# A change to a kernel

A Trainium2 kernel in raw Bass. Each change is traced through the code before it is run; then its result is given, and at the end why.

## The inputs

From the reference program:

~~~python
D_MODEL = 1024
BATCH = 1
SEQ = 512
DEPTH = 2
GRID_W = 64
CTX_LEN = 256
HEAD_DIM = 64
GROUP_W = D_MODEL // 4
A_HEADS = GROUP_W // HEAD_DIM
A_KV = A_HEADS // 2
B_HEADS = GROUP_W // HEAD_DIM
B_KV = B_HEADS // 2
F_CH = 64
F_GROUPS = GROUP_W // F_CH
R_HEADS = GROUP_W // HEAD_DIM
MIX_W = 4 * GROUP_W
Q_BLOCK = 128
WINDOW = 128
RET_CHUNK = 128
ROPE_THETA = 10000.0
FF_DIM = -(-8 * D_MODEL // (3 * 256)) * 256
ALPHA = (2.0 * DEPTH) ** 0.25
BETA = (8.0 * DEPTH) ** -0.25
NORM_EPS = 1e-6
NEG_INF = -1e30
F32 = jnp.float32
SPLITS = (A_HEADS * HEAD_DIM, A_KV * HEAD_DIM, A_KV * HEAD_DIM,
          B_HEADS * HEAD_DIM, B_KV * HEAD_DIM, B_KV * HEAD_DIM,
          F_GROUPS * F_CH,
          GROUP_W, GROUP_W, GROUP_W, GROUP_W)
SPLIT_IDX = tuple(int(i) for i in np.cumsum(SPLITS)[:-1])
IN_W = sum(SPLITS)
kernel_name = 'hybrid_parallel_group_dit_block'
_drawn_inputs = setup_inputs
def setup_inputs(seed: int = 0) -> dict:
    key = jax.random.key(seed)
    ks = jax.random.split(key, 20)
    D = D_MODEL
    def nrm(k, shape, s):
        return jax.random.normal(k, shape, F32) * s
    gamma0 = 1.0 - 2.0 ** (-5.0 - jnp.arange(R_HEADS, dtype=F32))
    decay_logit = jnp.log(gamma0 / (1.0 - gamma0))
    return {
        'x': nrm(ks[0], (BATCH, SEQ, D), 1.0),
        'c': nrm(ks[1], (BATCH, D), 1.0),
        'ctx': nrm(ks[2], (BATCH, CTX_LEN, D), 1.0),
        'c_ctx': nrm(ks[3], (D,), 1.0),
        'w_mod': nrm(ks[4], (DEPTH, D, 6 * D), 0.5 * D ** -0.5),
        'b_mod': nrm(ks[5], (DEPTH, 6 * D), 0.02),
        'w_in': nrm(ks[6], (DEPTH, D, IN_W), D ** -0.5),
        'a_q_norm': 1.0 + nrm(ks[7], (DEPTH, HEAD_DIM), 0.02),
        'a_k_norm': 1.0 + nrm(ks[8], (DEPTH, HEAD_DIM), 0.02),
        'b_sink': nrm(ks[9], (DEPTH, B_HEADS), 0.5),
        'f_mix': nrm(ks[10], (DEPTH, F_GROUPS, F_CH, F_CH), F_CH ** -0.5),
        'r_decay': decay_logit[None, None, :] + nrm(ks[11], (DEPTH, 2, R_HEADS), 0.05),
        'r_gn_w': 1.0 + nrm(ks[12], (DEPTH, GROUP_W), 0.02),
        'w_out': nrm(ks[13], (DEPTH, MIX_W, D), BETA * MIX_W ** -0.5),
        'ln1_w': 1.0 + nrm(ks[14], (DEPTH, D), 0.02),
        'ln1_b': nrm(ks[15], (DEPTH, D), 0.02),
        'w_gate_up': nrm(ks[16], (DEPTH, D, 2 * FF_DIM), D ** -0.5),
        'w_down': nrm(ks[17], (DEPTH, FF_DIM, D), BETA * FF_DIM ** -0.5),
        'ln2_w': 1.0 + nrm(ks[18], (DEPTH, D), 0.02),
        'ln2_b': nrm(ks[19], (DEPTH, D), 0.02),
    }
def setup_inputs(seed=0):
    import zlib
    import numpy as np
    out = dict(_drawn_inputs(seed))
    spreads = {}
    factors = {'ctx': 3.921,
     'c_ctx': 2.954,
     'b_mod': 5.306,
     'a_q_norm': 33.922,
     'a_k_norm': 29.09,
     'b_sink': 25.64,
     'r_gn_w': 51.831}
    for name, (base, spread) in spreads.items():
        noise = np.random.default_rng([zlib.crc32(name.encode()), seed]).standard_normal(out[name].shape)
        drawn = base * np.exp(spread * noise) if base else spread * noise
        out[name] = __import__('jax').numpy.asarray(drawn.astype(out[name].dtype))
    for name, factor in factors.items():
        out[name] = (out[name] * factor).astype(out[name].dtype)
    return out
~~~

## The kernel

This version passes the check below. Parts that the changes do not touch are left out, as marked.

~~~python
from contextlib import ExitStack
import numpy as np
import concourse.bass as bass
from concourse import mybir
ALU = mybir.AluOpType
ACT = mybir.ActivationFunctionType
F32 = mybir.dt.float32
R32 = mybir.dt.float32r
AX = mybir.AxisListType.X
P = 128
D = 1024
DEPTH = 2
CTX, SEQ = 256, 512
TOK = CTX + SEQ
NT = TOK // P
CT = CTX // P
HD = 64
# ... lines 18 to 20 left out
KC = D // P
GRID_W = 64
ALPHA = (2.0 * DEPTH) ** 0.25
# ... lines 24 to 31 left out
def plan():
    order = [(0, "modA")]
    for l in range(DEPTH):
        order += [(l, "win"), (l, "modB")]
        if l + 1 < DEPTH:
# ... lines 37 to 51 left out
def tables():
# ... lines 53 to 64 left out
    for name, a in (("rope_grid", grid), ("rope_seq", seq)):
        t[name] = a.reshape(SEQ // P, P, 2, HD).transpose(1, 0, 2, 3).astype(f)
# ... lines 67 to 69 left out
    a = 2 * np.pi * (np.outer(np.arange(HD), np.arange(HD)) % HD) / HD
    ch = np.zeros((P, 2, P))
    for g in range(2):
        s = slice(g * HD, g * HD + HD)
        ch[s, 0, s] = np.cos(a) / np.sqrt(HD)
        ch[s, 1, s] = -np.sin(a) / np.sqrt(HD)
    t["chan"] = ch.astype(f)
    for name, n in (("dft_lat", SEQ), ("dft_ctx", CTX)):
# ... lines 78 to 82 left out
def build(nc, x, c, ctx_in, c_ctx, w_mod, b_mod, w_in, a_q_norm, a_k_norm, b_sink, f_mix, r_decay,
          r_gn_w, w_out, ln1_w, ln1_b, w_gate_up, w_down, ln2_w, ln2_b, out):
    tab = {k: nc.inline_tensor(v, name="tab_" + k)[tuple(slice(None) for _ in v.shape)] for k, v in tables().items()}
    stack = ExitStack()
    with stack:
        base = (nc.sbuf_base + 63) // 64 * 64
        at = [base]
        def place(name, shape, dt=F32, offset=None):
            size = int(np.prod(shape[1:])) * 4
            if offset is None:
                offset = at[0]
                at[0] += (size + 31) // 32 * 32
# ... lines 95 to 100 stand in the diff
        stage = place("stage", [P, 2, 2048])
        ring_hi = place("ring_hi", [P, RING, 512], R32)
        ring_lo = place("ring_lo", [P, RING, 512], R32)
        PR = at[0]
        at[0] += 62720
        BR = at[0]
        at[0] += 16384
        qk_attn = {"A": place("qk_A", [P, 3, TOK], offset=PR), "B": place("qk_B", [P, 3, TOK], offset=PR + 12288)}
        v_attn = {"A": place("v_A", [P, NT, P], offset=PR + 9216), "B": place("v_B", [P, NT, P], offset=PR + 21504)}
        q_ret = place("q_ret", [P, 2, TOK], offset=PR + 24576)
        k_ret = place("k_ret", [P, 2, TOK], offset=PR + 30720)
        v_ret = place("v_ret", [P, NT, 256], offset=PR + 36864)
        gate_ret = place("gate_ret", [P, NT, 256], offset=PR + 43008)
        u_four = place("u_four", [P, 2, TOK], offset=PR + 49152)
        post = place("post", [P, 2, 512], offset=PR + 55296)
        rope_grid = place("rope_grid", [P, 4, 2, HD], offset=PR + 60160)
# ... lines 117 to 119 left out
        probs = place("probs", [P, 3, TOK], offset=BR)
        probs_T = place("probs_T", [P, 2, TOK], offset=BR + 9216)
        o_attn = place("o_attn", [P, 2, 256], offset=PR + 55296)
        delta = place("delta", [P, 1152], offset=PR + 55296)
        ctx_part = place("ctx_part", [P, 640], offset=PR + 60160)
        strip = place("strip", [P, 2, 896], offset=BR)
        strip_ctx = place("strip_ctx", [P, 2, 640], offset=BR + 7168)
        decayed = place("decayed", [P, 2, 512], offset=BR + 12288)
        dft_lat = place("dft_lat", [P, 4, 2, 512], offset=PR)
        o_ret = place("o_ret", [P, NT, 256], offset=PR + 16384)
        g_mat = place("g_mat", [P, 2, 256], offset=PR + 22528)
        dft_ctx = place("dft_ctx", [P, 2, 2, 256], offset=PR + 24576)
        chan = place("chan", [P, 2, P], offset=PR + 28672)
        mix_bd = place("mix_bd", [P, 2, P], offset=PR + 29696)
        y_ret = place("y_ret", [P, 2, 256], offset=PR + 30720)
        gn_w = place("gn_w", [P, 256], offset=PR + 32768)
        four_ab = place("four_ab", [P, NT, 512], offset=BR)
        hid = place("hid", [P, HALF, TOK], offset=PR)
        silu_g = place("silu_g", [P, 2, TOK], offset=PR + 33792)
        hs_hi = place("hs_hi", [P, 3, TOK], R32, offset=PR + 39936)
        hs_lo = place("hs_lo", [P, 3, TOK], R32, offset=PR + 49152)
        xn = place("xn", [P, 2, D], offset=PR + 39936)
        hbuf = place("hbuf", [P, 2, D], offset=PR + 48128)
        bc = place("bc", [P, 4, D], offset=BR)
        mod_acc_ffn = place("mod_acc_ffn", [P, 2, 2, 512], offset=PR + 39936)
        mod_tmp_ffn = place("mod_tmp_ffn", [P, 512], offset=PR + 48128)
        ident = place("ident", [P, P])
        rope_seq = place("rope_seq", [P, 4, 2, HD])
        padded = place("padded", [P, 4, P], offset=at[0] - 2048)
        mask = place("mask", [P, 2, P])
        mod_row = place("mod_row", [3, 2, 512])
        qk_w = place("qk_w", [P, 2, HD])
        st = place("st", [P, NT, 34])
        c_row = place("c_row", [2 * KC, P], offset=PR)
        c_silu = place("c_silu", [P, 2, KC])
        mod_col = place("mod_col", [P, 4, KC, 2])
# ... lines 156 to 173 left out
        assert at[0] <= nc.sbuf_usable_end, at[0]
        ps = stack.enter_context(nc.psum_tensor("ps", [P, 8, 512], F32))
        sems = {}
        def sem(*name):
            key = "_".join(str(n) for n in name)
            if key not in sems:
                sems[key] = stack.enter_context(nc.semaphore(key))
            return sems[key]
# ... lines 182 to 190 left out
        def tiles_of(l):
            return ALL if l < DEPTH - 1 else LAT
        def block_tiles(l, b):
            return tiles_of(l) if b in (2, 4) else ALL
        def pre_count(l, b, n):
            return sum(len(block_tiles(l, a)) for a in range(b)) + n + 1
        def unit_wait(e, u):
            e.wait_ge(unit_in[u % 2], 16 * UNITS[u][4])
        def unit_release_wait(e, u):
            _, n, slots, mods, _ = UNITS[u]
            if n:
                e.wait_ge(w_ready, slots)
            else:
                (l, seg), i = UNITS[u][0], (u - UNIT0[UNITS[u][0]])
                if (l, seg, i // 2) in FILL_NO:
                    item, k = (l, seg, i // 2), 4 * (i % 2 + 1)
                    e.wait_ge(mod_partial, KC * FILL_NO[item] + k)
                    if not on_vector(item):
                        e.wait_ge(mod_product, KC * POOL_NO[item] + k)
# ... lines 210 to 256 left out
        def ret_items(l):
            items = []
            for h in range(4):
                items += [(h, s, True) for s in ALL]
                if l < DEPTH - 1:
                    items += [(h, s, False) for s in range(CT)]
            return items
        def attn_fill(l):
            return [(l, "modB", i) for i in range(4)] + [(l + 1, "modA", i) for i in range(2 if l + 1 < DEPTH else 0)]
        def ret_fill(l):
            return [(l + 1, "modA", i) for i in range(2, 4 if l + 1 < DEPTH else 2)] + [(l, "modG", i) for i in range(2)]
        def ffn_fill(l):
            return [(l, "modC", i) for i in range(2)]
        FILL_NO = {item: n for n, item in enumerate(i for l in range(DEPTH)
# ... lines 271 to 273 left out
        POOL_NO = {item: n for n, item in enumerate(i for i in FILL_NO if not on_vector(i))}
# ... lines 275 to 279 left out
        NORMS = [("pre", 0)] + [(l, w) for l in range(DEPTH) for w in (1, 2)]
        def signals(name, l):
            if isinstance(l, tuple):
                if name == "scale_plus_1":
                    return 1
                if name == "h_half":
                    return 0 if l == (DEPTH - 1, 2) else NT if l[0] == "pre" else 2
                if l[0] == "pre":
                    return 0 if name in ("var1", "sd1") else NT
                return len(tiles_of(l[0]))
            nt, blocks = len(tiles_of(l)), [len(block_tiles(l, b)) for b in range(5)]
            n_attn, n_ret, need_ctx = len(attn_items(l)), len(ret_items(l)), l < DEPTH - 1
            return {
                "win_acc": sum(blocks) - 5, "wout_acc": 2 * (nt - 1), "dn_acc": 4 * (nt - 1),
                "pre_ready": sum(blocks), "post_ready": sum(blocks[:4]), "qk_T": sum(blocks[:4]),
                "qk_read": sum(blocks[:4]), "ssq_ready": NT, "rms_sd": NT, "qkw_in": 32 if l == 0 else 64,
# ... lines 296 to 302 stand in the diff
                "ab_done": nt, "ab_ready": nt, "gvar": nt, "gsd": nt, "y_ret_ready": nt, "y_T": nt, "y_hi": nt,
                "y_lo": nt, "four_done": 4 if need_ctx else 2, "four_hi": 4 if need_ctx else 2,
                "four_lo": 4 if need_ctx else 2, "norm_in": 64, "silu_ready": 2 * HALF, "hid_ready": 2 * HALF,
                "hid_hi": 4 * HALF, "hid_split": 4 * HALF, "wout_read": 2 * nt, "dn_read": 4 * nt,
            }[name]
        def need(e, name, l, n):
            before = NORMS[:NORMS.index(l)] if isinstance(l, tuple) else range(l)
            e.wait_ge(sem(name), n + sum(signals(name, k) for k in before))
        block = stack.enter_context(nc.Block())
        @block.sync
        def _(sp):
# ... lines 314 to 317 left out
            def rows(w, k0, n, c0, width):
# ... lines 319 to 322 left out
            for l, seg in ORDER:
                u0 = UNIT0[(l, seg)]
                if seg in MOD_BLOCKS:
                    for i, b in enumerate(MOD_BLOCKS[seg]):
# ... lines 327 to 330 left out
                        for h in range(2):
                            send(u0 + 2 * i + h, rows(w_mod[l], 4 * h, 4, b * 512, 512))
                elif seg == "win":
                    for b in range(4):
                        for h in range(2):
                            send(u0 + 2 * b + h, rows(w_in[l], 4 * h, 4, b * 512, 512))
                    send(u0 + 8, rows(w_in[l], 0, 8, 2048, 256))
                elif seg == "wout":
                    for i in range(4):
                        send(u0 + i, rows(w_out[l], 4 * (i % 2), 4, (i // 2) * 512, 512))
                elif seg[:2] == "gu":
                    f0 = HALF * int(seg[2])
                    dst = [stage[:, q, :].rearrange("p (k g c) -> p k g c", k=KC, g=2) for q in range(2)]
# ... lines 344 to 355 left out
                else:
                    f0 = HALF * int(seg[2])
                    for i in range(6):
                        k0 = f0 + 4 * (i % 3)
                        send(u0 + i, rows(w_down[l], k0, SEGMENTS[seg][i], (i // 3) * 512, 512))
            for n, t in enumerate(LAT):
# ... lines 362 to 365 left out
        def _(pool):
            def split(g, par, j, n_hi):
                nc.gpsimd.tensor_scalar(ring_hi[:, g % RING, :], stage[:, par, j * 512:(j + 1) * 512], 1.0, 0.0,
                                        ALU.mult, ALU.add).then_inc(w_hi, 1)
# ... lines 370 to 372 left out
            def mod_terms(item, k):
                l, seg, i = item
                u, n = UNIT0[(l, seg)] + 2 * i + k // 4, POOL_NO[item]
                if k % 4 == 0:
                    unit_wait(pool, u)
                if k == 0 and FILL_NO[item] >= 2:
                    pool.wait_ge(mod_summed, FILL_NO[item] - 1)
                sums, tmp = partial_sums(item)
                acc = sums[:, 1, :]
                nc.gpsimd.tensor_scalar(tmp if k else acc, stage[:, u % 2, (k % 4) * 512:(k % 4 + 1) * 512],
                                        c_silu[:, 1, k:k + 1], 0.0, ALU.mult, ALU.add).then_inc(mod_product, 1)
                pool.wait_ge(mod_product, KC * n + k + 1)
                if k:
                    nc.gpsimd.tensor_tensor(acc, acc, tmp, ALU.add).then_inc(mod_added, 1)
                    pool.wait_ge(mod_added, (KC - 1) * n + k)
            def pads(l):
                items, rets = attn_items(l), ret_items(l)
                need(pool, "qk_read", l, sum(len(block_tiles(l, b)) for b in range(4)))
# ... lines 391 to 396 stand in the diff
                fill = attn_fill(l)
                for i, (g, t, h, _) in enumerate(items):
                    rows = slice((h // 2) * HD, (h // 2) * HD + HD)
                    if i >= 4:
                        need(pool, "scores_ready", l, i - 3)
                    nc.gpsimd.tensor_scalar(padded[rows, h, :], qk_attn[g][rows, h % 2, t * P:(t + 1) * P], 1.0, 0.0,
                                            ALU.mult, ALU.add).then_inc(sem("q_pad"), 1)
                    if i // 8 < len(fill):
                        need(pool, "q_pad", l, i + 1)
# ... lines 406 to 421 stand in the diff
                nc.gpsimd.tensor_tensor(act_lo[:, :, c], hbuf[:, n % 2, :].rearrange("p (k t) -> p k t", k=KC),
                                        act_hi[:, :, c].bitcast(F32), ALU.subtract).then_inc(sem("act_ready"), 1)
            norm_before = {(l, "win"): ("pre", 0) if l == 0 else (l - 1, 2) for l in range(DEPTH)}
            norm_before.update({(l, "gu0"): (l, 1) for l in range(DEPTH)})
            for l, seg in ORDER:
                u0, g0 = UNIT0[(l, seg)], SLOT0[(l, seg)]
                if seg == "wout":
                    pads(l)
                if seg == "modC":
                    need(pool, "hid_ready", l, HALF - 2)
                    for item in ffn_fill(l):
                        if not on_vector(item):
                            for k in range(KC):
                                mod_terms(item, k)
# ... lines 436 to 438 left out
                if (l, seg) in norm_before:
                    key = norm_before[(l, seg)]
                    tiles = tiles_of(key[0]) if key[0] != "pre" else ALL
                    lows = [(key, n, t) for n, t in enumerate(tiles)]
# ... lines 443 to 455 left out
        def _(pe):
# ... lines 457 to 460 left out
            def mod_segment(l, seg):
                for i, b in enumerate(MOD_BLOCKS[seg]):
# ... lines 463 to 488 left out
            def mod_sums(item, bank):
                l, seg, i = item
                m = BLOCK0[(l, seg)] + i
                pe.wait_ge(mod_partial, KC * (FILL_NO[item] + 1))
                if not on_vector(item):
                    pe.wait_ge(mod_added, (KC - 1) * (POOL_NO[item] + 1))
# ... lines 495 to 575 left out
            def attention(l):
# ... lines 577 to 579 left out
                def scores(i):
                    g, t, h, keys = items[i]
                    q = padded[:, h, :]
                    kT = qk_attn[g]
                    need(pe, "q_pad", l, i + 1)
# ... lines 585 to 595 left out
                    for r, (c0, k0, m) in enumerate(runs):
# ... lines 597 to 600 left out
                        for a, (kk, which) in enumerate(masks):
# ... lines 602 to 605 left out
                def transpose_probs(i):
                    _, _, _, keys = items[i]
# ... lines 608 to 617 left out
                def values(i):
# ... lines 619 to 625 left out
                    for a, k in enumerate(keys):
                        mm = nc.tensor.matmul(ps[:, 6, 0:HD], probs_T[:, i % 2, a * P:(a + 1) * P],
                                              v_attn[g][:, k, (h // 2) * HD:(h // 2 + 1) * HD],
                                              start=(a == 0), stop=(a == len(keys) - 1))
                    mm.then_inc(sem("values_done"), 1)
                def out_T(q):
                    need(pe, "o_read", l, 4 * q + 4)
                    i, r = divmod(4 * q + 7, 8)
                    if 0 < i <= len(fill):
                        pe.wait_ge(mod_row_ready, BLOCK0[fill[i - 1][:2]] + fill[i - 1][2] + 1)
                        if r == 7:
                            pe.wait_ge(mod_out_read, MOD_OUT[fill[i - 1]][0] + 1)
# ... lines 638 to 640 left out
                fill = attn_fill(l)
                for s in range(total + 5):
# ... lines 643 to 651 left out
                    if q in (2, 4) and 0 < i <= len(fill):
                        need(pe, "o_T_lo", l, (s - 3) // 4)
                        (mod_sums if q == 2 else mod_columns)(fill[i - 1], 7)
            def retention(l):
                items = ret_items(l)
                per = len(items) // 4
                need_ctx = l < DEPTH - 1
                n_t = len(tiles_of(l))
# ... lines 660 to 672 stand in the diff
                    need(pe, "decayed_ready", l, i + 1)
                    first = i % per == 0
                    if first and h >= 2:
                        need(pe, "o_ret_ready", l, h - 1)
                    queries = range(4) if lat else range(2)
                    for a in queries:
                        col = (a if lat else 4 + a) * HD
                        mm = nc.tensor.matmul(ps[:, 2 + h % 2, col:col + HD], decayed[:, i % 2, a * P:(a + 1) * P],
                                              v_ret[:, s, h * HD:(h + 1) * HD], start=(first and a == 0),
                                              stop=(i % per == per - 1 and a == queries[-1]), skip_group_check=True)
                    mm.then_inc(sem("ret_values"), 1)
                fill = ret_fill(l)
                for s in range(len(items) + 2):
# ... lines 686 to 690 left out
                    if q == 1 and 0 < i <= len(fill):
                        mod_sums(fill[i - 1], 5)
                    if q == 3 and 0 < i <= len(fill) and fill[i - 1][1] != "modG":
                        mod_columns(fill[i - 1], 6)
            def fourier(l):
                need_ctx = l < DEPTH - 1
                tiles = tiles_of(l)
                need(pe, "four_in", l, 16 * (7 if need_ctx else 6))
# ... lines 699 to 701 left out
                for ch in range(2):
                    for w in range(2):
                        mm = nc.tensor.matmul(ps[:, 4, ch * 256 + w * P:ch * 256 + (w + 1) * P], chan[:, w, :], mix_bd[:, ch, :],
# ... lines 705 to 707 left out
                for n, t in enumerate(tiles):
# ... lines 709 to 725 left out
                if need_ctx:
                    for ch in range(2):
                        n = 0
                        for t in range(CT):
                            for w in range(2):
                                o = ch * 256 + w * P
                                mm = nc.tensor.matmul(ps[:, ch, 0:CTX], four_ab[:, t, o:o + P], dft_ctx[:, t, w, :],
# ... lines 733 to 735 left out
                for n, t in enumerate(tiles):
# ... lines 737 to 742 left out
            def mix_out(l):
# ... lines 744 to 748 left out
                need(pe, "four_lo", l, 4 if l < DEPTH - 1 else 2)
# ... lines 750 to 847 left out
            nc.tensor.transpose(ps[:, 0, 0:2 * KC], c_row[:, :], ident[0:2 * KC, 0:2 * KC]).then_inc(sem("c_T"), 1)
# ... lines 849 to 855 left out
                need(pe, "pre_ready", l, pre_count(l, 4, len(tiles) - 1))
# ... lines 857 to 874 left out
        def _(act):
# ... lines 876 to 953 left out
            def project(l):
# ... lines 955 to 968 left out
                for b in range(5):
                    if 0 < b < 4:
                        if b == 1:
                            for n, t in enumerate(ALL):
                                need(act, "ssq_ready", l, n + 1)
                                a.activation(rms[:, t, :], ssq[:, t, :], ACT.Sqrt, bias=eps[:, :], scale=1.0 / HD).then_inc(sem("rms_sd"), 1)
# ... lines 975 to 977 left out
                    for n, t in enumerate(tiles):
# ... lines 979 to 995 left out
                        ins.then_inc(sem("pre_ready"), 1)
                for n, t in enumerate(block_tiles(l, 3)):
                    read_T(3, n, t)
            def attention(l):
# ... lines 1000 to 1021 left out
                def out_hi(q):
                    g, t, _, _ = items[4 * q]
# ... lines 1024 to 1027 left out
                fill = attn_fill(l)
                for s in range(total + 5):
# ... lines 1030 to 1036 left out
                    if q in (2, 4) and 0 < i <= len(fill):
                        (mod_rows if q == 2 else mod_columns)(fill[i - 1], 7)
            def retention(l):
                items = ret_items(l)
                per = len(items) // 4
                need_ctx = l < DEPTH - 1
                need(act, "lg_in", l, 16)
                a.activation(lg_raw[:, :], lg_raw[:, :], ACT.Exp, scale=-1.0).then_inc(sem("lg_exp"), 1)
                need(act, "lg_exp", l, 1)
                a.activation(lg_raw[:, :], lg_raw[:, :], ACT.Ln, bias=1.0).then_inc(sem("lg_ln"), 1)
# ... lines 1047 to 1056 left out
                def head_out(h):
                    need(act, "ret_values", l, per * (h + 1))
                    src = ps[:, 2 + h % 2, :].rearrange("p (t v) -> p t v", v=HD)
                    if need_ctx:
                        a.activation(o_ret[:, 0:CT, h * HD:(h + 1) * HD], src[:, 4:6, :], ACT.Copy, scale=0.125)
                    a.activation(o_ret[:, CT:NT, h * HD:(h + 1) * HD], src[:, 0:4, :], ACT.Copy, scale=0.125).then_inc(sem("o_ret_ready"), 1)
                strips(0)
                strips(1)
                fill = ret_fill(l)
                for h in range(4):
                    head_out(h)
                    if h + 2 < 4:
                        strips(h + 2)
                    if h < len(fill):
                        mod_rows(fill[h], 5)
                        if fill[h][1] != "modG":
                            mod_columns(fill[h], 6)
            def fourier(l):
                need_ctx = l < DEPTH - 1
                tiles = tiles_of(l)
                need(act, "ret_scores", l, len(ret_items(l)))
                if need_ctx:
                    act.dma_start(dft_ctx[:, :, :, :], tab["dft_ctx"]).then_inc(sem("four_in"), 16)
                act.dma_start(chan[:, :, :], tab["chan"]).then_inc(sem("four_in"), 16)
                need(act, "mix_zero", l, 1)
                for g in range(4):
                    r = slice((g % 2) * HD, (g % 2) * HD + HD)
                    act.dma_start(mix_bd[r, g // 2, r], f_mix[l, g]).then_inc(sem("four_in"), 16)
                act.dma_start(gn_w[:, :], r_gn_w[l].partition_broadcast(P)).then_inc(sem("gn_in"), 16)
                need(act, "g_done", l, 1)
                a.activation(g_mat[:, :, :], ps[:, 4, :].rearrange("p (c n) -> p c n", c=2), ACT.Copy).then_inc(sem("g_ready"), 1)
                need(act, "ret_values", l, len(ret_items(l)))
                def group_sd(n):
                    need(act, "gvar", l, n + 1)
                    a.activation(gsd[:, n % 2, :], gmv[:, n % 2, :, 1], ACT.Sqrt, bias=eps[:, :]).then_inc(sem("gsd"), 1)
                group_sd(0)
                group_sd(1)
                for n, t in enumerate(tiles):
                    need(act, "ab_done", l, n + 1)
                    a.activation(four_ab[:, t, :], ps[:, 4 + (n + 1) % 2, :], ACT.Copy).then_inc(sem("ab_ready"), 1)
                for ch in range(2):
                    need(act, "four_done", l, ch + 1)
                    a.activation(act_hi[:, 4 + ch, CTX:TOK], ps[:, 6 + ch, :], ACT.Copy).then_inc(sem("four_hi"), 1)
                if need_ctx:
                    for ch in range(2):
                        need(act, "four_done", l, 2 + ch + 1)
                        a.activation(act_hi[:, 4 + ch, 0:CTX], ps[:, ch, 0:CTX], ACT.Copy).then_inc(sem("four_hi"), 1)
                for n, t in enumerate(tiles):
# ... lines 1105 to 1112 left out
            def gate_half(l, fh):
                width, parts = (384, 2) if l < DEPTH - 1 else (512, 1)
                lo_col = 0 if l < DEPTH - 1 else CTX
                g0 = SLOT0[(l, f"gu{fh}")]
                def chunk(e, done, free):
                    act.wait_ge(ring_used, done)
                    if free is not None:
                        need(act, "hid_ready", l, free)
                    ins = a.activation(silu_g[:, e, lo_col:TOK].rearrange("p (r n) -> p r n", r=parts),
# ... lines 1122 to 1129 left out
            def down_hi(l, fh):
                cols = slice(0 if l < DEPTH - 1 else CTX, TOK)
                need(act, "hid_ready", l, (fh + 1) * HALF)
                for p in (2 * fh, 2 * fh + 1):
                    for j in range(HALF):
                        hid_slot_wait(act, l, p, j)
                        a.activation(hid_slot(p, j)[0][:, cols], hid[:, j, cols], ACT.Copy).then_inc(sem("hid_hi"), 1)
            act.dma_start(c_row[0:KC, :], c[0].rearrange("(k p) -> k p", p=P)).then_inc(c_in, 16)
            act.dma_start(c_row[KC:2 * KC, :], c_ctx.rearrange("(k p) -> k p", p=P)).then_inc(c_in, 16)
            act.dma_start(sel[:, :], tab["sel"]).then_inc(const_in, 16)
            act.dma_start(ident[:, :], tab["ident"]).then_inc(const_in, 16)
            act.dma_start(rope_seq[:, :, :, :], tab["rope_seq"]).then_inc(const_in, 16)
            act.dma_start(mask[:, :, :], tab["mask"]).then_inc(const_in, 16)
            act.dma_start(rope_grid[:, :, :, :], tab["rope_grid"]).then_inc(const_in, 16)
# ... lines 1144 to 1148 left out
            a.activation(c_silu[:, :, :], ps[:, 0, 0:2 * KC].rearrange("p (s k) -> p s k", s=2), ACT.Copy).then_inc(c_ready, 1)
# ... lines 1150 to 1153 left out
            for l in range(DEPTH):
# ... lines 1155 to 1158 left out
                if l > 0:
                    act.dma_start(rope_grid[:, :, :, :], tab["rope_grid"]).then_inc(sem("qkw_in"), 16)
                    act.dma_start(rope_seq[:, :, :, :], tab["rope_seq"]).then_inc(sem("qkw_in"), 16)
                act.dma_start(sink[:, :], b_sink[l].partition_broadcast(P)).then_inc(sem("sink_in"), 16)
                act.dma_start(lg_raw[:, :], r_decay[l].rearrange("a b -> (a b)").partition_broadcast(P)).then_inc(sem("lg_in"), 16)
                project(l)
                need(act, "sink_in", l, 16)
                need(act, "post_ready", l, pre_count(l, 3, NT - 1))
                attention(l)
                need(act, "values_done", l, len(attn_items(l)))
                need(act, "o_T", l, 2 * nt)
                act.dma_start(delta[:, :], tab["delta"]).then_inc(sem("delta_in"), 16)
                act.dma_start(dft_lat[:, :, :, :], tab["dft_lat"]).then_inc(sem("four_in"), 16)
                retention(l)
                fourier(l)
                need(act, "four_done", l, 4 if l < DEPTH - 1 else 2)
                load_norm(l, ln1_w, ln1_b)
                mod_gates(l, "modG")
                norm_steps((l, 1), tiles)
                load_norm(l, ln2_w, ln2_b)
                gate_half(l, 0)
                for i, item in enumerate(ffn_fill(l)):
                    mod_rows(item, i)
# ... lines 1182 to 1187 left out
        def _(dve):
# ... lines 1189 to 1195 left out
            def done(ins, name):
                raised[name] = raised.get(name, 0) + 1
                ins.then_inc(sem(name), 1)
                dve.wait_ge(sem(name), raised[name])
            def low(dst, src, high):
                return v.tensor_tensor(dst, src, high.bitcast(F32), ALU.subtract)
            def residual(l, seg, p, n, t, nt, last_slot, half, fresh):
                acc_wait(dve, l, seg, p, n, nt, last_slot)
                y = ps[:, t, :]
                cols = slice(half * 512, half * 512 + 512)
                link(v.tensor_tensor(y, y, bc[:, 0 if t >= CT else 1, cols], ALU.mult))
                if fresh:
                    ins = v.scalar_tensor_tensor(X[:, t, cols], X[:, t, cols], ALPHA, y, ALU.mult, ALU.add)
                else:
                    ins = v.tensor_tensor(X[:, t, cols], X[:, t, cols], y, ALU.add)
                done(ins, seg + "_read")
            def half_stats(t, o, h):
                return v.bn_stats(st[:, t, o + 6 * h:o + 6 * h + 6], X[:, t, h * 512:(h + 1) * 512])
            def variance(t, o, signal):
                done(v.bn_aggr(st[:, t, o + 12:o + 14], st[:, t, o:o + 12]), signal)
            def norm_steps(key, tiles, first):
                last = key == (DEPTH - 1, 2)
                which = 0 if key[1] != 1 else 1
                if not last:
# ... lines 1220 to 1222 left out
                    done(v.tensor_scalar_add(mod_col[:, 2 * which + 1, :, :], mod_col[:, 2 * which + 1, :, :], 1.0), "scale_plus_1")
                for step in range(len(tiles) + 3):
                    for s in (3, 2, 1, 0):
# ... lines 1226 to 1229 left out
                        if s == 3 and not last and shared_modulation(key, n):
# ... lines 1231 to 1234 left out
                            for k in range(4):
                                ins = v.tensor_scalar(hbuf[:, n % 2, k * P:(k + 1) * P], ps[:, 6, k * P:(k + 1) * P],
                                                      mod_col[:, 2 * which + 1, k, stream:stream + 1],
                                                      mod_col[:, 2 * which, k, stream:stream + 1], ALU.mult, ALU.add)
                            done(ins, "h_half")
# ... lines 1240 to 1243 left out
                        elif s == 1:
                            if first:
# ... lines 1246 to 1249 left out
                                link(v.scalar_tensor_tensor(X[:, t, :], X[:, t, :], st[:, t, 12:13], bc[:, 2, :],
                                                            ALU.subtract, ALU.mult))
                                ins = v.scalar_tensor_tensor(X[:, t, :], X[:, t, :], st[:, t, 15:16], bc[:, 3, :],
# ... lines 1253 to 1265 left out
            def project(l):
# ... lines 1267 to 1271 left out
                def rotate(dst, src, heads, grid, t):
# ... lines 1273 to 1281 left out
                    for s in range(2):
                        ins = v.tensor_tensor(t5[:, :, :, s, :], s5[:, :, :, 1 - s, :],
# ... lines 1284 to 1290 left out
                def arrange(b, n, t):
# ... lines 1292 to 1296 left out
                    if b == 0:
# ... lines 1298 to 1305 left out
                        ins = v.tensor_tensor(dst[:, 256:384].rearrange("p (h d) -> p h d", d=HD),
# ... lines 1307 to 1325 left out
                    done(ins, "post_ready")
                    tp[0] += 1
                need(dve, "qkw_in", l, 32 if l == 0 else 64)
                for b in range(4):
                    tiles = block_tiles(l, b)
                    if b == 0:
                        for n, t in enumerate(tiles):
                            need(dve, "pre_ready", l, n + 1)
                            link(v.tensor_tensor(tmp2[:, 0:384], pre[:, t, 0:384], pre[:, t, 0:384], ALU.mult))
                            done(v.reduce_sum(ssq[:, t, :], tmp2[:, 0:384].rearrange("p (h d) -> p h d", d=HD), AX), "ssq_ready")
                    for n, t in enumerate(tiles):
                        need(dve, "pre_ready", l, pre_count(l, b, n))
                        arrange(b, n, t)
            def mod_terms(item, k):
                l, seg, i = item
                u = UNIT0[(l, seg)] + 2 * i + k // 4
                if k % 4 == 0:
                    unit_wait(dve, u)
                if k == 0 and FILL_NO[item] >= 2:
                    dve.wait_ge(mod_summed, FILL_NO[item] - 1)
                w = stage[:, u % 2, (k % 4) * 512:(k % 4 + 1) * 512]
                for o in range(2 if on_vector(item) else 1):
                    acc, c_k = partial_sums(item)[0][:, o, :], c_silu[:, o, k:k + 1]
                    if k == 0:
                        ins = v.tensor_scalar_mul(acc, w, c_k)
                    else:
                        ins = v.scalar_tensor_tensor(acc, w, c_k, acc, ALU.mult, ALU.add)
                done(ins, "mod_partial")
            def attention(l):
                items = attn_items(l)
                total = len(items)
                fill = attn_fill(l)
                def maxima(i):
# ... lines 1359 to 1361 left out
                    m = slice(i % 4, i % 4 + 1)
# ... lines 1363 to 1365 left out
                    else:
                        ins = v.tensor_scalar(negmax[:, m], rowmax[:, m], -0.125, nsink[:, h:h + 1], ALU.mult, ALU.min)
                    done(ins, "neg_ready")
                def read_T(i):
# ... lines 1370 to 1374 left out
                    done(v.tensor_copy(probs_T[:, i % 2, 0:n], ps[:, 4, 0:n]), "probs_T_ready")
                def output(i):
                    g, t, h, keys = items[i]
                    m = slice(i % 4, i % 4 + 1)
                    q = i // 4
                    if g == "B":
                        link(v.tensor_tensor(expsum[:, m], expsum[:, m], expsink[:, m], ALU.add))
# ... lines 1382 to 1384 left out
                        need(dve, "o_T", l, q - 1)
                    done(v.tensor_scalar_mul(o_attn[:, q % 2, h * HD:(h + 1) * HD], ps[:, 6, 0:HD],
                                        rden[:, m]), "o_read")
                def out_low(q):
                    g, t, _, _ = items[4 * q]
                    need(dve, "o_hi", l, q + 1)
                    ch = 0 if g == "A" else 2
                    c = slice(t * P, (t + 1) * P)
                    done(low(act_lo[:, ch:ch + 2, c], ps[:, 7, 256:512].rearrange("p (k t) -> p k t", t=P),
                        act_hi[:, ch:ch + 2, c]), "o_T_lo")
                need(dve, "sink_in", l, 16)
                link(v.tensor_scalar_mul(nsink[:, :], sink[:, :], -1.0))
                for s in range(total + 5):
                    if s < total:
                        maxima(s)
                    if 2 <= s < total + 2:
                        read_T(s - 2)
                    if 3 <= s < total + 3:
                        need(dve, "probs_ready", l, s - 2)
                        output(s - 3)
                    if s >= 4 and (s - 4) % 4 == 3 and s - 4 < total:
                        out_low((s - 4) // 4)
                    if s // 8 < len(fill):
                        mod_terms(fill[s // 8], s % 8)
            def retention(l):
                items = ret_items(l)
                per = len(items) // 4
                def strip_arg(h):
                    link(v.tensor_scalar_mul(strip[:, h % 2, :], delta[:, 0:896], lg[:, 0, h:h + 1]))
                    done(v.scalar_tensor_tensor(strip[:, h % 2, :], delta[:, 0:896], lg[:, 1, h:h + 1], strip[:, h % 2, :],
                                           ALU.mult, ALU.min), "strip_arg")
                def strip_end(h):
                    need(dve, "strip_exp", l, 3 * (h + 1))
                    v.tensor_tensor(strip[:, h % 2, 384:512], strip[:, h % 2, 384:512], ident[:, :], ALU.add)
                    done(v.tensor_tensor(strip_ctx[:, h % 2, :], strip_ctx[:, h % 2, :], ctx_part[:, :], ALU.add), "strip_ready")
                def decays(h):
                    need(dve, "strip_ready", l, h + 1)
                    for i in range(per * h, per * (h + 1)):
                        _, s, lat = items[i]
                        need(dve, "ret_scores", l, i + 1)
                        if i >= 2:
                            need(dve, "ret_values", l, i - 1)
                        n = SEQ if lat else CTX
# ... lines 1428 to 1432 left out
                        done(v.tensor_tensor(decayed[:, i % 2, 0:n], ps[:, i % 2, 0:n], d, ALU.mult), "decayed_ready")
                        if i // 8 < len(fill):
                            mod_terms(fill[i // 8], i % 8)
                fill = ret_fill(l)
                need(dve, "lg_ln", l, 1)
# ... lines 1438 to 1440 left out
                need(dve, "delta_in", l, 16)
# ... lines 1442 to 1453 left out
            def fourier(l):
                need_ctx = l < DEPTH - 1
                tiles = tiles_of(l)
                def group_norm(n):
                    t = tiles[n]
                    e = n % 2
                    v.tensor_tensor(gate_ret[:, t, :], gate_ret[:, t, :], gn_w[:, :], ALU.mult)
                    for h in range(4):
                        ins = v.bn_stats(gst[:, e, h, :], o_ret[:, t, h * HD:(h + 1) * HD])
# ... lines 1463 to 1465 left out
                    done(ins, "gvar")
                    need(dve, "gsd", l, n + 1)
                    link(v.reciprocal(grs[:, e, :], gsd[:, e, :]))
                    if n >= 2:
                        need(dve, "y_T", l, n - 1)
                    for h in range(4):
                        c = slice(h * HD, (h + 1) * HD)
                        ins = v.tensor_scalar(y_ret[:, e, c], o_ret[:, t, c], gmv[:, e, h, 0:1], grs[:, e, h:h + 1],
                                              ALU.subtract, ALU.mult)
                    link(ins)
                    done(v.tensor_tensor(y_ret[:, e, :], y_ret[:, e, :], gate_ret[:, t, :], ALU.mult), "y_ret_ready")
                done(v.memset(mix_bd[:, :, :], 0.0), "mix_zero")
                need(dve, "gn_in", l, 16)
                need(dve, "o_ret_ready", l, 4)
                group_norm(0)
                group_norm(1)
                for n in range(4 if need_ctx else 2):
                    need(dve, "four_hi", l, n + 1)
                    ch = n % 2
                    src, c = (ps[:, 6 + ch, :], slice(CTX, TOK)) if n < 2 else (ps[:, ch, 0:CTX], slice(0, CTX))
                    done(low(act_lo[:, 4 + ch, c], src, act_hi[:, 4 + ch, c]), "four_lo")
                for n, t in enumerate(tiles):
                    need(dve, "y_hi", l, n + 1)
                    c = slice(t * P, (t + 1) * P)
                    done(low(act_lo[:, 6:8, c], ps[:, 4 + n % 2, 0:256].rearrange("p (k t) -> p k t", t=P),
# ... lines 1491 to 1493 left out
            def up_half(l, fh):
                width, parts = (384, 2) if l < DEPTH - 1 else (512, 1)
                lo_col = 0 if l < DEPTH - 1 else CTX
                def chunk(e, j, ready):
                    need(dve, "silu_ready", l, ready)
                    pat = dict(r=parts)
                    done(v.tensor_tensor(hid[:, j, lo_col:TOK].rearrange("p (r n) -> p r n", **pat),
                                    silu_g[:, e, lo_col:TOK].rearrange("p (r n) -> p r n", **pat),
                                    ps[:, 4 * e + 2:4 * e + 2 + parts, 0:width], ALU.mult), "hid_ready")
                for f in range(HALF):
                    chunk(f % 2, f, fh * HALF + f + 1)
                    if fh == 0 and f >= HALF - 3 and f - (HALF - 3) < 2:
                        for k in range(KC):
                            mod_terms(ffn_fill(l)[f - (HALF - 3)], k)
            def down_low(l, fh):
                tiles = tiles_of(l)
                nt = len(tiles)
                cols = slice(0 if l < DEPTH - 1 else CTX, TOK)
                def lows(p, js):
                    for j in js:
                        hi_, lo_ = hid_slot(p, j)
                        need(dve, "hid_hi", l, p * HALF + j + 1)
                        done(low(lo_[:, cols], hid[:, j, cols], hi_[:, cols]), "hid_split")
# ... lines 1517 to 1519 left out
                for n, t in enumerate(tiles):
# ... lines 1521 to 1524 left out
                if fh == 0:
                    for n, t in enumerate(tiles):
# ... lines 1527 to 1530 left out
            done(v.memset(eps[:, :], EPS), "eps_ready")
# ... lines 1532 to 1535 left out
            for l in range(DEPTH):
# ... lines 1537 to 1544 left out
                for n, t in enumerate(tiles):
# ... lines 1546 to 1581 left out
~~~

## The check

Each version is built for the chip and then run in the instruction-level simulator with its race detector on. The run must end, and the outputs must be finite and agree with the reference within bounds. A version can fail by a data race, a semaphore race, a deadlock, NaN or inf, wrong values, a read of memory that it has not written, or a refusal by the build. The simulator fills memory that was never written with NaN and refuses most reads of bytes that still belong to an earlier tile.

## Change 1, to the kernel above

~~~diff
--- before.py
+++ after.py
@@ -95,6 +95,7 @@
             return nc.alloc_sbuf_tensor_at(name, shape, dt, offset=offset)
         X = place("resid", [P, NT, D])
         act_hi = place("act_hi", [P, KC, TOK], R32)
+        q_pad_ret = place("q_pad_ret", [P, 2, TOK], offset=at[0] - 4 * TOK * 4)
         act_lo = place("act_lo", [P, KC, TOK], R32)
         mod_acc = place("mod_acc", [P, 2, 2, 512], offset=at[0] - 4 * TOK * 4)
         mod_tmp = place("mod_tmp", [P, 512], offset=at[0] - 4 * TOK * 4 + 8192)
@@ -296,7 +297,7 @@
                 "scores_ready": n_attn, "neg_ready": n_attn, "probs_ready": n_attn, "probs_T_done": n_attn,
                 "probs_T_ready": n_attn, "probs_T2_ready": sum(len(i[3]) > 4 for i in attn_items(l)),
                 "values_done": n_attn, "o_read": n_attn, "o_T": 2 * nt, "o_hi": 2 * nt, "o_T_lo": 2 * nt,
-                "sink_in": 16, "lg_in": 16, "lg_exp": 1, "pad_zero": 1, "q_pad": n_attn, "k_pad": n_ret, "lg_ln": 1, "delta_in": 16,
+                "sink_in": 16, "lg_in": 16, "lg_exp": 1, "pad_zero": 1, "q_pad": n_attn, "ret_q_pad": 4, "lg_ln": 1, "delta_in": 16,
                 "ret_scores": n_ret, "decayed_ready": n_ret, "ret_values": n_ret, "o_ret_ready": 4,
                 "strip_arg": 4, "strip_exp": 12, "strip_ready": 4,
                 "four_in": 16 * (7 if need_ctx else 6), "gn_in": 16, "mix_zero": 1, "g_done": 1, "g_ready": 1,
@@ -391,6 +392,9 @@
                 for a in range(2):
                     other = slice((1 - a) * HD, (1 - a) * HD + HD)
                     z = nc.gpsimd.memset(padded[other, 2 * a:2 * a + 2, :], 0.0)
+                need(pool, "pre_ready", l, pre_count(l, 4, len(block_tiles(l, 4)) - 1))
+                for a in range(2):
+                    z = nc.gpsimd.memset(q_pad_ret[slice((1 - a) * HD, (1 - a) * HD + HD), a, :], 0.0)
                 z.then_inc(sem("pad_zero"), 1)
                 need(pool, "pad_zero", l, 1)
                 pool.wait_ge(c_ready, 1)
@@ -406,16 +410,21 @@
                         mod_terms(fill[i // 8], i % 8)
                 need(pool, "scores_ready", l, len(items))
                 fill = ret_fill(l)
-                for i, (h, s, _) in enumerate(rets):
+                def ret_pad(h):
                     rows = slice((h % 2) * HD, (h % 2) * HD + HD)
-                    if i >= 2:
-                        need(pool, "ret_scores", l, i - 1)
-                    nc.gpsimd.tensor_scalar(padded[rows, 2 * (h % 2) + i % 2, :], k_ret[rows, h // 2, s * P:(s + 1) * P],
-                                            1.0, 0.0, ALU.mult, ALU.add).then_inc(sem("k_pad"), 1)
-                    if i // 8 < len(fill):
-                        need(pool, "k_pad", l, i + 1)
-                        mod_terms(fill[i // 8], i % 8)
-                need(pool, "k_pad", l, len(rets))
+                    if h >= 2:
+                        need(pool, "ret_scores", l, (h - 1) * (len(rets) // 4))
+                    nc.gpsimd.tensor_scalar(q_pad_ret[rows, h % 2, :], q_ret[rows, h // 2, :], 1.0, 0.0,
+                                            ALU.mult, ALU.add).then_inc(sem("ret_q_pad"), 1)
+                    need(pool, "ret_q_pad", l, h + 1)
+                ret_pad(0)
+                ret_pad(1)
+                for h in range(4):
+                    if h < len(fill):
+                        for k in range(KC):
+                            mod_terms(fill[h], k)
+                    if h + 2 < 4:
+                        ret_pad(h + 2)
             def norm_low(key, n, t):
                 c = slice(t * P, (t + 1) * P)
                 need(pool, "h_hi", key, n + 1)
@@ -660,13 +669,13 @@
                 def scores(i):
                     h, s, lat = items[i]
                     cols = slice(CTX, TOK) if lat else slice(0, CTX)
-                    need(pe, "k_pad", l, i + 1)
+                    need(pe, "ret_q_pad", l, h + 1)
                     if i >= 2:
                         need(pe, "decayed_ready", l, i - 1)
                     elif i == 0:
                         need(pe, "probs_ready", l, len(attn_items(l)))
-                    mm = nc.tensor.matmul(ps[:, i % 2, 0:cols.stop - cols.start], padded[:, 2 * (h % 2) + i % 2, :],
-                                          q_ret[:, h // 2, cols], start=True, stop=True)
+                    mm = nc.tensor.matmul(ps[:, i % 2, 0:cols.stop - cols.start], k_ret[:, h // 2, s * P:(s + 1) * P],
+                                          q_pad_ret[:, h % 2, cols], start=True, stop=True)
                     mm.then_inc(sem("ret_scores"), 1)
                 def values(i):
                     h, s, lat = items[i]
~~~

### Trace

1. The hunks in order.
   - Placement: new `q_pad_ret` [P,2,768] F32 at `at[0] - 4*TOK*4`, taken just after `act_hi`.
   - `signals`: `k_pad` (n_ret) leaves and `ret_q_pad` (4) enters.
   - `pads`, head: a wait on `pre_ready` and two memsets of `q_pad_ret`; `z.then_inc` moves to the last of them.
   - `pads`, tail: per-item padding of k into `padded` becomes per-head padding of q; `mod_terms` runs in blocks of 8.
   - PE `scores`: stationary `k_ret`, moving `q_pad_ret`, wait on `ret_q_pad`.

2. Placement. `act_hi` is 8·768·4 = 24576 bytes, so its last 12288 bytes are chunks 4 to 7. `q_pad_ret` takes 6144 of them, which is chunks 4 and 5. An explicit offset leaves `at[0]` alone, so `act_lo`, `mod_acc` and `mod_tmp` keep their places and no space is added. `mod_acc` and `mod_tmp` lie in the last half of `act_lo`, a different buffer. Lines 156 to 173 hold other placements and are left out.

3. Do the memsets destroy `act_hi` chunks 4 and 5 while the win matmuls still need them? The added wait is `pre_count(l, 4, len(block_tiles(l, 4)) - 1)`: the blocks before 4 plus all of block 4. At l=0 that is 6·5 = 30; at l=1 it is 6+6+4+6+4 = 26. Both equal `sum(blocks)`, the `pre_ready` total in `signals`. ACT raises the last one in its b=4 pass, after block 4's products. The Trainium skill states that matmuls complete in program order, so earlier win reads have finished. The pool's own `norm_low` reads of `act_hi` lead those matmuls through `act_ready`. Closed by the added wait.

4. Can that wait hang? In `project`, ACT raises block 4's `pre_ready` before the final `read_T(3, n, t)` calls, and the pool already waited on all of `qk_read`. Win splits precede `wout` in the pool's ORDER, so PE is not waiting on `pads` for win. No cycle.

5. Later writers of the overlaid chunks. Attention's `out_low` uses `act_hi` channels 0:4 only (`ch = 0 if g == "A" else 2`, two wide). Fourier writes `act_hi[:, 4 + ch, ...]` on ACT, after `need(act, "ret_scores", l, len(ret_items(l)))`. All PE reads of `q_pad_ret` are therefore done, and each followed the pool's writes through `ret_q_pad`. y output uses channels 6:8. Closed by the `ret_scores` wait.

6. Zeros. Slot 0 has rows 64..127 cleared and slot 1 rows 0..63. Heads 0 and 2 write rows 0..63 of slot 0; heads 1 and 3 write rows 64..127 of slot 1. Does `pad_zero` on only the last memset cover the others? It covers slot 1 rows 0..63 directly. The Trainium skill states that each Q7 core processes its own queue in order, that even idle cores send a request, and that completion needs all eight. The last memset's completion therefore follows every core's earlier share. The pool then waits on `pad_zero` before any pad copy, so `ret_q_pad` carries these writes to PE.

7. Values. Formerly k had zeros on the other head's 64 rows; now q has. `k_ret[:, h // 2, s*P:(s+1)*P]` is [128,128], both heads of the pair, and block 3 fills it for ALL tiles in either layer. Zero times finite k leaves the one-head product. Both operands are F32 in SBUF, starting at partition 0, N is 512 or 256, one bank. Legal and equal.

8. Who orders the `k_ret` writes before PE's direct read? The pool waits on all of `qk_read`, then later raises `ret_q_pad`, which PE awaits. The writing lines in `read_T` are left out, but the former pool reader of `k_ret` had exactly that `qk_read` guard, so PE receives the same order transitively.

9. `ret_pad` reads `q_ret[rows, h // 2, :]`, all 768 columns. In layer 1, `block_tiles(1, 2)` is LAT. Block 2 is columns 1024..1535: 256 Fourier and 256 retention q. So `q_ret` columns 0..255 are not written in layer 1. Is this unwritten memory? `q_ret` starts at PR+24576; its context columns cover 24576..25599 and 27648..28671. `hid` chunks 8 and 9 start at exactly those offsets (8·3072 and 9·3072), and layer 0 writes all columns of them. The bytes are finite leftovers, not NaN fill. In raw placement no pool hands these bytes over, so no tile release is involved.

10. Does the leftover matter, or race? Layer 1 has only `lat` True items, so PE reads `q_pad_ret[..., CTX:TOK]` and never the leftover columns. The `hid` write is followed by down products, the norm, win and `pre_ready` before the pool reads. `dft_ctx` would overwrite 24576 onward, but only with `need_ctx` and after all `ret_scores`; `chan`, `mix_bd` and `gn_w` are loaded after all `ret_scores` too. For `mix_bd`'s DVE memset, the last decay has already seen the last `ret_scores`. Closed: dead copy of initialised bytes.

11. Slot reuse. h=2 waits for `ret_scores` = 1·per, h=3 for 2·per. At l=0 (per 8) these are 8 and 16; at l=1 (per 6) they are 6 and 12. Head 0 occupies items 0..per-1, so its reads of slot 0 are finished, and head 1's likewise for slot 1. `need` adds the earlier layer's 32 for `ret_scores` and 4 for `ret_q_pad`, matching `signals`. PE awaits h+1: 1, 2, 3, 4.

12. Block-wise fill, l=0, four items. Pool order: pad0, pad1, fill0, pad2, fill1, pad3, fill2, fill3. Heads 0 and 1 give PE and DVE items 0..15. Fill0 needs its two staged units and an attention sum, none dependent on head 2. Fill1's units need units two earlier freed by DVE at items 3 and 7, which are reachable. pad3 needs 16 scores; score 15 waits on 14 decays, where DVE is in fill1, already loaded. Fill2 needs `mod_summed` for fill0, made by PE's `mod_sums` after fill0's `mod_partial` and `mod_added`, both available. Fill3 needs fill1's sum, while head 2 and 3 pads are already issued. No cycle.

13. l=1, two fill items, 6 items per head. Heads 0 and 1 reach item 11. Fill1's second unit needs DVE at item 7; available. pad3 needs 12 scores, and the items through 9 that DVE must finish use fill1's loaded units. PE's wait for fill1's sum follows at head 2, and the pool's fill1 needs nothing that PE does after that wait. A unit cannot be overwritten early: release still waits on `mod_product` and `mod_partial` both. Closes.

14. Removed block. `padded` is no longer touched in retention; its old `ret_scores` waits go with it. The pool still waits on `scores_ready` for all attention items before retention. Next-layer `rope_seq` over `padded` follows attention's PE reads on the same chain as before. The closing `k_pad` wait is replaced by a wait inside each `ret_pad`. The printed uses of `k_pad` all vanish.

15. Weighing. No fault stands. The riskiest new access is the overlay of `q_pad_ret` on `act_hi` chunks 4 and 5, closed before by the `pre_ready` wait and after by ACT's `ret_scores` wait. The second is the layer 1 read of leftover `q_ret` columns, finite and never used by a matmul. Residual doubt lies in the omitted placements and `read_T` lines. The forecast is that it passes.

Verdict before the run: it passes the check (chance of passing: 86 in 100).

### Result

The version read memory that it had not written, or went out of bounds.

~~~text
RuntimeError: Attempt to read data for sbuf tensor q_ret_62 (id: 19) accessed memory that's potentially conflicting with
  - hid_89 (line 95, 
~~~

## Trying a fix

The message, cut after `hid_89 (line 95, `, says that a read of `q_ret_62` touched bytes last claimed by `hid`. `q_ret` starts at PR + 24576, `hid` at PR with 3072 bytes a chunk, so `hid` chunks 8 and 9 cover all of `q_ret`. Layer 0 writes them. In layer 1 `block_tiles(1, 2)` is `LAT`, so only columns 256 to 767 of `q_ret` are written again; columns 0 to 255 still belong to `hid`. The new `ret_pad` reads `q_ret[rows, h // 2, :]`, all 768. Finite leftovers do not make that read allowed. The former matmul took `q_ret[:, h // 2, cols]`, in layer 1 only `CTX:TOK`. The pad copy must keep to that range. Writing the missing columns instead would add work that no score needs.

~~~diff
--- before.py
+++ after.py
@@ -415,5 +415,6 @@
                     if h >= 2:
                         need(pool, "ret_scores", l, (h - 1) * (len(rets) // 4))
-                    nc.gpsimd.tensor_scalar(q_pad_ret[rows, h % 2, :], q_ret[rows, h // 2, :], 1.0, 0.0,
+                    cols = slice(0 if l < DEPTH - 1 else CTX, TOK)
+                    nc.gpsimd.tensor_scalar(q_pad_ret[rows, h % 2, cols], q_ret[rows, h // 2, cols], 1.0, 0.0,
                                             ALU.mult, ALU.add).then_inc(sem("ret_q_pad"), 1)
                     need(pool, "ret_q_pad", l, h + 1)
~~~

In layer 1 both sides of the copy now cover 512 columns, exactly what the layer's matmuls read; layer 0 still copies all 768. No semaphore count or placement changes. The uncopied columns of `q_pad_ret` have no layer 1 reader. What remains is a fault hidden behind the stop: layer 1's overlay on `act_hi`, or the block-wise fill with 6 items a head. Both appear ordered, so a pass is likely. Chance of passing: 87 in 100.

The patched version passed the check.

The pass confirms that narrowing the copy's columns in layer 1 is enough; it tests no wider choice, and the patched version was not run on a chip. The patch cures the fault: the read of bytes that `hid` owned is gone, and no wait is added. It gives up nothing of the change, since the columns left out have no layer 1 reader. No other printed place shows the same slip. The lines of `read_T` that write `q_ret` are left out, so that layer 1 writes only its latent columns is inferred from `block_tiles`; the message and the pass agree with it.

## Why change 1 failed

The rule comes from the stated check: most reads of bytes have to be under the name that last wrote them, and here that holds even where tensors are placed by explicit offsets. Before the change the printed retention reader, PE, kept to it through `cols`, which is `CTX:TOK` for every layer 1 item. The code indicates that only the checker objects: the copied leftovers land in columns that no layer 1 matmul reads. No chip run was made.

The trace in hindsight. Step 9 reached the exact bytes. It went wrong in closing them with "In raw placement no pool hands these bytes over, so no tile release is involved." That assumed ownership is tracked only for pool tiles. The stated check "refuses most reads of bytes that still belong to an earlier tile", and `place` gives each view its own named tensor through `nc.alloc_sbuf_tensor_at`.

Step 10 then answered a different question. That the values are finite, ordered and never read by a matmul is sound reasoning for the result's values, but it does not make the read legal. Step 15 ranked the read second and dismissed it on the same ground.

The `LAT` tile list, the `:` in `ret_pad` and the old `q_ret[:, h // 2, cols]` showed the widened read before the run. The arithmetic of steps 2, 3 and 11 recounts correctly, and the pass of the patched version bears out the forecast that the other changes fit the check.

To carry over. When a copy replaces a sliced operand with a whole row of an overlaid buffer, check for each layer that every copied column was written under that buffer's name since the overlay last wrote it. This checker refuses the read even when the leftover values are never used.
